# A change to a kernel

A Trainium2 kernel in Tile. Each change is traced through the code before it is run; then its result is given, and at the end why.

## The inputs

From the reference program:

~~~python
D_MODEL = 1024
BATCH = 1
SEQ = 256
DEPTH = 2
CTX_LEN = 256
GRID_W = 64
N_MOD = 9
EPS = 1e-6
FFN_RESIDUAL = 0.5
D_FF = 2816
HEAD_DIM = 64
ROPE_PAIRS = HEAD_DIM // 4
ROPE_THETA = 10000.0
BLOCK = 128
A_HEADS = 8
A_KV = 2
WINDOW = 128
B_HEADS = 8
B_KV = 2
C_HEADS = 4
C_HEAD_DIM = 128
C_CONV = 5
MLSTM_CHUNK = 64
F_BIAS_LO = 3.0
F_BIAS_HI = 6.0
A_WIDTH = A_HEADS * HEAD_DIM
A_KV_WIDTH = A_KV * HEAD_DIM
B_WIDTH = B_HEADS * HEAD_DIM
B_KV_WIDTH = B_KV * HEAD_DIM
C_WIDTH = C_HEADS * C_HEAD_DIM
BRANCH_WIDTH = 512
N_BRANCH = 3
IN_SIZES = (A_WIDTH, A_KV_WIDTH, A_KV_WIDTH, B_WIDTH, B_KV_WIDTH, B_KV_WIDTH, C_WIDTH, C_WIDTH, C_WIDTH, C_WIDTH, 4 * C_HEADS, N_BRANCH * D_MODEL)
IN_WIDTH = sum(IN_SIZES)
kernel_name = 'hybrid_diffusion_trunk'
_drawn_inputs = setup_inputs
def setup_inputs(seed: int = 0) -> dict:
    key = jax.random.key(seed)
    ks = jax.random.split(key, 20)
    f32 = jnp.float32
    def nrm(k, shape, scale):
        return jax.random.normal(k, shape, f32) * scale
    L = DEPTH
    i_bias = nrm(ks[15], (L, 2, C_HEADS), 0.1)
    f_bias = jnp.linspace(F_BIAS_LO, F_BIAS_HI, C_HEADS, dtype=f32) + nrm(ks[16], (L, 2, C_HEADS), 0.1)
    return {
        'x': nrm(ks[0], (BATCH, SEQ, D_MODEL), 1.0),
        'c': nrm(ks[1], (BATCH, D_MODEL), 1.0),
        'ctx': nrm(ks[2], (BATCH, CTX_LEN, D_MODEL), 1.0),
        'c_ctx': nrm(ks[3], (D_MODEL,), 1.0),
        'w_ada': nrm(ks[4], (L, D_MODEL, N_MOD * D_MODEL), 0.5 * D_MODEL ** -0.5),
        'b_ada': nrm(ks[5], (L, N_MOD * D_MODEL), 0.01),
        'norm_g': 1.0 + nrm(ks[6], (L, 6, D_MODEL), 0.02),
        'ffn_w_gate': nrm(ks[7], (L, 2, D_MODEL, D_FF), D_MODEL ** -0.5),
        'ffn_w_up': nrm(ks[8], (L, 2, D_MODEL, D_FF), D_MODEL ** -0.5),
        'ffn_w_down': nrm(ks[9], (L, 2, D_FF, D_MODEL), D_FF ** -0.5),
        'w_in': nrm(ks[10], (L, D_MODEL, IN_WIDTH), D_MODEL ** -0.5),
        'attn_sink': nrm(ks[11], (L, A_HEADS), 0.5),
        'qk_norm_g': 1.0 + nrm(ks[12], (L, 2, HEAD_DIM), 0.02),
        'conv_w': nrm(ks[13], (L, C_CONV, 2 * C_WIDTH), C_CONV ** -0.5),
        'conv_b': nrm(ks[14], (L, 2 * C_WIDTH), 0.01),
        'mlstm_gate_b': jnp.stack([i_bias, f_bias], axis=2).reshape(L, 4 * C_HEADS),
        'mlstm_norm_g': 1.0 + nrm(ks[17], (L, C_WIDTH), 0.02),
        'w_branch': nrm(ks[18], (L, N_BRANCH, BRANCH_WIDTH, D_MODEL), BRANCH_WIDTH ** -0.5),
        'w_out': nrm(ks[19], (L, D_MODEL, D_MODEL), D_MODEL ** -0.5),
    }
def setup_inputs(seed=0):
    import zlib
    import numpy as np
    out = dict(_drawn_inputs(seed))
    spreads = {}
    factors = {'norm_g': 3.604,
     'attn_sink': 8.0,
     'qk_norm_g': 8.0,
     'conv_b': 50.845,
     'mlstm_norm_g': 7.449}
    for name, (base, spread) in spreads.items():
        noise = np.random.default_rng([zlib.crc32(name.encode()), seed]).standard_normal(out[name].shape)
        drawn = base * np.exp(spread * noise) if base else spread * noise
        out[name] = __import__('jax').numpy.asarray(drawn.astype(out[name].dtype))
    for name, factor in factors.items():
        out[name] = (out[name] * factor).astype(out[name].dtype)
    return out
~~~

## The kernel

This version passes the check below. Parts that the changes do not touch are left out, as marked.

~~~python
import math
from contextlib import ExitStack
import numpy as np
import concourse.bass as bass
import concourse.tile as tile
from concourse import mybir
from concourse._compat import with_exitstack
F32 = mybir.dt.float32
F32R = mybir.dt.float32r
I32 = mybir.dt.int32
AF = mybir.ActivationFunctionType
ALU = mybir.AluOpType
AX = mybir.AxisListType
P = 128
D = 1024
NK = 8
# ... lines 17 to 23 stand in the diff
M_SCALE = 128.0 ** -0.5
RSQRT_SEED = 1597463007.0
C_QA, C_KA, C_VA, C_QB, C_KB, C_VB, C_QM, C_KM, C_VM, C_OM, C_GM, C_GL = (
    0, 512, 640, 768, 1280, 1408, 1536, 2048, 2560, 3072, 3584, 3600)
FWD_BLK = {2: 0, 3: 1, 0: 2, 1: 3}
BWD_BLK = {3: 0, 2: 1, 1: 2, 0: 3}
SEQ_TB = ({b: t for t, b in FWD_BLK.items()}, {b: t for t, b in BWD_BLK.items()})
# ... lines 31 to 43 stand in the diff
        pool = lambda name, bufs, **kw: ctx.enter_context(tc.tile_pool(name=name, bufs=bufs, **kw))
        self.cp = pool("const", 1)
        self.lp = pool("layer", 1)
        self.sp = pool("slots", N_SLOT)
        self.wp = pool("weights", N_HI)
        self.tp = pool("tmp", 2)
        self.pp = pool("psum", 8, space=bass.MemoryType.PSUM)
# ... lines 51 to 54 left out
    def nm(self, s):
        self.uid += 1
        return f"{s}_{self.uid}"
    def psum(self):
        return self.pp.tile([P, 512], F32, tag="ps", name=self.nm("ps"))
    def slot(self, shape, dt=F32):
        return self.sp.tile(shape, dt, tag="slot", name=self.nm("slot"))
    def t512(self, shape=None, dt=F32):
        return self.tp.tile(shape or [P, 512], dt, tag="t512", name=self.nm("t5"), bufs=7)
    def t1024(self, shape=None):
        return self.tp.tile(shape or [P, 1024], F32, tag="t1024", name=self.nm("t10"), bufs=3)
    def small(self, n=16):
        return self.tp.tile([P, n], F32, tag="small", name=self.nm("sm"), bufs=16)
    def unit_src(self, key):
        a, kind = self.a, key[0]
        if kind == "ada":
            _, l, g, k, pr = key
            c0 = g * 2048 + pr * 1024
            return a["w_ada"][l, k * P:(k + 1) * P, c0:c0 + 1024], (1024,), False
        if kind == "gu":
            _, l, i, f, w = key
            return a["w_gu"][l, i, f, w], (NK, P), True
        if kind == "down":
            _, l, i, n, fs = key
            f0, nf = fs[0], len(fs)
            src = a["w_down"][l, i, f0 * P:(f0 + nf) * P, n * 512:(n + 1) * 512]
            return src.rearrange("(f p) c -> p f c", p=P), (nf, 512), True
        if kind == "tok":
            _, l, name, ks, n = key
            src = a["w_" + name][l, ks[0] * P:(ks[-1] + 1) * P, :]
            return src.rearrange("(k p) c -> p k c", p=P), (len(ks), n), True
        if kind == "fm":
            _, l, j = key
            return a["w_fm"][l, j], (NK, P), True
        if kind == "br":
            _, l, n, jp = key
            return a["w_br"][l, n, jp], (4, 256), True
        if kind == "out":
            _, l, n, ks = key
# ... lines 94 to 96 left out
    def dma_unit(self, key):
        src, shape, split = self.unit_src(key)
        n = int(np.prod(shape))
        raw = self.wp.tile([P, n], F32, tag="raw", name=self.nm("raw"), bufs=N_RAW)
# ... lines 101 to 103 left out
    def cvt_unit(self, st):
        raw, shape, split = st
# ... lines 106 to 108 left out
        hi = self.wp.tile([P, n], F32R, tag="hi", name=self.nm("hi"))
        lo = self.wp.tile([P, n], F32R, tag="lo", name=self.nm("lo"))
# ... lines 111 to 114 left out
    def run_tasks(self, tasks):
        keys = [k for ks, _ in tasks for k in ks]
        raws, ready = {}, {}
        nd = ncv = pos = 0
        for ks, fn in tasks:
            use = pos + len(ks)
            want = min(len(keys), use + LA_CVT)
            while ncv < want:
                while nd <= ncv:
                    raws[nd] = self.dma_unit(keys[nd])
                    nd += 1
                ready[ncv] = self.cvt_unit(raws.pop(ncv))
                ncv += 1
            while nd < min(len(keys), ncv + LA_DMA):
                raws[nd] = self.dma_unit(keys[nd])
                nd += 1
            fn([ready.pop(i) for i in range(pos, use)])
            pos = use
    def split(self, hi, lo, src):
        self.nc.scalar.activation(out=hi, in_=src, func=AF.Copy)
        self.nc.vector.tensor_tensor(out=lo, in0=src, in1=hi.bitcast(F32), op=ALU.subtract)
    def mm3(self, out, lh, ll, rh, rl, start, stop):
        mm = self.nc.tensor.matmul
        mm(out, lh, rh, start=start, stop=False)
        mm(out, lh, rl, start=False, stop=False)
        mm(out, ll, rh, start=False, stop=stop)
    def copy(self, out, in_):
        self.flip ^= 1
        if self.flip:
            self.nc.scalar.activation(out=out, in_=in_, func=AF.Copy)
# ... lines 145 to 161 stand in the diff
        nc, a, cp = self.nc, self.a, self.cp
        def load(name, shape, src):
            t = cp.tile(shape, F32, name=name)
            nc.scalar.dma_start(t, src)
            return t
        self.sc = load("sc", [P, NK, 32], a["cT"])
# ... lines 168 to 174 left out
        self.X = [cp.tile([P, 2, D], F32, name=f"X{s}") for s in range(2)]
        for s, nme in enumerate(("x", "ctx")):
            nc.scalar.dma_start(self.X[s], a[nme].rearrange("(b p) d -> p b d", p=P))
        nc.scalar.activation(out=self.sc, in_=self.sc, func=AF.Silu)
    def load_layer(self, name, shape, src, bufs=1):
# ... lines 180 to 182 left out
    def ada_consts(self, l):
        lp = self.lp
        self.L[l] = dict(
            ngT=self.load_layer("ngT", [P, 6, NK], self.a["ngT"][l], 2),
            modT=lp.tile([P, 18, 4, 2], F32, tag="modT", name=self.nm("modT"), bufs=2),
            A=lp.tile([P, 3, NK, 2], F32, tag="Amod", name=self.nm("Amod"), bufs=2),
            rows={})
    def mixer_consts(self, l):
# ... lines 191 to 196 left out
        self.mgT = load("mgT", [P, 4], a["mgT"][l])
# ... lines 198 to 203 left out
        for w in range(2):
            cg = lp.tile([P, 2, 64], F32, tag=f"cosg{w}", name=self.nm("cosg"))
            sg = lp.tile([P, 2, 64], F32, tag=f"sing{w}", name=self.nm("sing"))
# ... lines 207 to 214 left out
    def ada_tasks(self, l, g):
# ... lines 216 to 218 left out
        st = {}
        out = []
        def mk(k):
            def fn(units):
                if k == 0:
                    if g == 0:
                        self.ada_consts(l)
                    st["ps"] = self.psum()
                ps = st["ps"]
                for j in range(nj):
                    u = units[j // 2]
                    nc.tensor.matmul(ps[32 * j:32 * j + 32, :], self.sc[:, k, :],
                                     u[:, (j % 2) * 512:(j % 2) * 512 + 512],
                                     start=(k == 0), stop=False, skip_group_check=True)
                if k == NK - 1:
                    bt = self.t512([18, 512])
                    nc.scalar.dma_start(bt, self.a["b_ada"][l])
                    for j in range(nj):
                        c = 4 * g + j
                        nc.tensor.matmul(ps[32 * j:32 * j + 32, :], self.ident[:18, c:c + 1].to_broadcast([18, 32]), bt,
                                         start=False, stop=True, skip_group_check=True)
                    self.ada_finish(self.L[l], g, nj, ps)
# ... lines 241 to 244 left out
    def ada_finish(self, M, g, nj, ps):
# ... lines 246 to 249 left out
        if g in (1, 2, 4):
            k = (1, 2, 4).index(g)
            h = 64 * (k % 2)
            if k % 2 == 0:
                M["rows"][k // 2] = self.lp.tile([P, 512], F32, tag=f"grow{k // 2}", name=self.nm("grow"))
            nc.vector.tensor_copy(M["rows"][k // 2][h:h + 64], ps[h:h + 64])
        pt = self.psum()
# ... lines 257 to 259 left out
        nc.vector.tensor_copy(M["modT"][:, 4 * g:4 * g + nj], src)
        for k in range(3):
            cb = 2 * (3 * k + 1)
            if cb // 4 == g:
                A = M["A"][:, k].rearrange("p (c i) s -> p c i s", c=2)
                ng = M["ngT"][:, 2 * k, :].rearrange("p (c i) -> p c i", c=2)
                for s in range(2):
                    nc.vector.scalar_tensor_tensor(out=A[:, :, :, s], in0=M["modT"][:, cb:cb + 2, :, s], scalar=1.0,
                                                   in1=ng, op0=ALU.add, op1=ALU.mult)
    def gate_task(self, l, k, weight, streams):
        nc = self.nc
        def fn(_):
            rows = self.L[l]["rows"][k // 2]
            ngb = self.t1024()
            nc.scalar.dma_start(ngb, self.a["norm_g"][l, 2 * k + 1].partition_broadcast(P))
            G = self.slot([P, 2, D])
            h0 = 64 * (k % 2)
            for s in streams:
                for h in range(2):
                    r = h0 + 32 * h + s
                    ps = self.psum()
                    nc.tensor.matmul(ps, self.ident[h0:h0 + 64, r:r + 1].to_broadcast([64, P]),
                                     rows[h0:h0 + 64, :], start=True, stop=True)
                    nc.vector.scalar_tensor_tensor(out=G[:, s, h * 512:(h + 1) * 512], in0=ps, scalar=weight,
                                                   in1=ngb[:, h * 512:(h + 1) * 512], op0=ALU.mult, op1=ALU.mult)
                self.Gt[s] = G[:, s, :]
        return [([], fn)]
    def prenorm(self, l, k, s, st):
        nc = self.nc
        M = self.L[l]
        if "hi" not in st:
            st["hi"] = [self.slot([P, 4, T], F32R) for _ in range(2)]
            st["lo"] = [self.slot([P, 4, T], F32R) for _ in range(2)]
        ss = self.small()
        X = self.X[s]
        for b in range(2):
            junk = self.t1024()
            nc.scalar.activation(out=junk, in_=X[:, b, :], func=AF.Square, accum_out=ss[:, b:b + 1])
        r = self.rsqrt(ss[:, :2], 2, 1.0 / D)
        xn = []
        for b in range(2):
            t = self.t1024()
            nc.scalar.activation(out=t, in_=X[:, b, :], func=AF.Copy, scale=r[:, b:b + 1])
            xn.append(t)
        for c2 in range(4):
            pt = self.psum()
            for ci in range(2):
                c = 2 * c2 + ci
                for b in range(2):
                    o = ci * 256 + b * P
                    nc.tensor.transpose(pt[:, o:o + P], xn[b][:, c * P:(c + 1) * P], self.ident)
            h = self.t512()
# ... lines 312 to 320 stand in the diff
            dl = st["lo"][c // 4][:, c % 4:c % 4 + 2, s * 256:s * 256 + 256]
            self.split(dh, dl, hv)
    def post_evac(self, st, ps, tb, n, add):
        nc = self.nc
        if "Y" not in st:
            st["Y"] = {}
        s, b = tb // 2, tb % 2
        if s not in st["Y"]:
            st["Y"][s] = self.slot([P, 2, D])
        y = st["Y"][s][:, b, n * 512:(n + 1) * 512]
        if add:
            nc.vector.tensor_tensor(out=y, in0=ps, in1=y, op=ALU.add)
        else:
            self.copy(y, ps)
    def post_half(self, st, tb, n):
        nc = self.nc
        s, b = tb // 2, tb % 2
        if "ss" not in st:
            st["ss"] = {}
        if s not in st["ss"]:
            st["ss"][s] = self.tp.tile([P, 4], F32, tag="pss", name=self.nm("pss"), bufs=4)
        y = st["Y"][s][:, b, n * 512:(n + 1) * 512]
        junk = self.t512()
        nc.scalar.activation(out=junk, in_=y, func=AF.Square, accum_out=st["ss"][s][:, 2 * n + b:2 * n + b + 1])
        nc.vector.tensor_tensor(out=y, in0=y, in1=self.Gt[s][:, n * 512:(n + 1) * 512], op=ALU.mult)
    def post_finish(self, st, s):
        nc = self.nc
        sq = self.small()
        ss = st["ss"][s]
        nc.vector.tensor_tensor(out=sq[:, :2], in0=ss[:, 0:2], in1=ss[:, 2:4], op=ALU.add)
        r = self.rsqrt(sq[:, :2], 2, 1.0 / D)
# ... lines 352 to 414 stand in the diff
        out = []
# ... lines 416 to 426 stand in the diff
                        self.mm3(ds[tb][:, :n], lh, ll, u[0][:, x, :], u[1][:, x, :], k == 0, k == NK - 1)
                    if gi == ngroups - 1:
# ... lines 429 to 434 stand in the diff
        cb = cos[:, tb, :].unsqueeze(1).to_broadcast([P, nh, 64])
        h3 = lambda x: x.rearrange("p (h d) -> p h d", d=64)
        v.tensor_tensor(out=h3(t), in0=h3(src), in1=cb, op=ALU.mult)
        h5 = lambda x: x.rearrange("p (h x w r) -> p h x w r", x=2, w=2, r=16)
        sq = sin[:, tb, :].rearrange("p (x w r) -> p x w r", x=2, w=2)
        for w in range(2):
            sb = sq[:, :, w, :].unsqueeze(1).to_broadcast([P, nh, 2, 16])
            v.tensor_tensor(out=h5(dst)[:, :, :, w, :], in0=h5(src)[:, :, :, 1 - w, :], in1=sb, op=ALU.mult)
        v.tensor_tensor(out=dst, in0=dst, in1=t, op=ALU.add)
    def headnorm(self, dst, src, nh):
        nc = self.nc
        sq = self.t512()[:, :nh * 64]
        nc.scalar.activation(out=sq, in_=src, func=AF.Square)
        ss = self.small()
        nc.vector.tensor_reduce(out=ss[:, :nh], in_=sq.rearrange("p (h d) -> p h d", d=64), axis=AX.X, op=ALU.add)
        r = self.rsqrt(ss[:, :nh], nh, 1.0 / 64)
        nc.vector.tensor_tensor(out=dst.rearrange("p (h d) -> p h d", d=64), in0=src.rearrange("p (h d) -> p h d", d=64),
                                in1=r.unsqueeze(2).to_broadcast([P, nh, 64]), op=ALU.mult)
    def qk_finish(self, src, nh, tb, branch, w, dst):
        nc = self.nc
        n = nh * 64
        q = self.t512()[:, :n]
# ... lines 457 to 461 left out
        else:
            xn = self.t512()[:, :n]
# ... lines 464 to 466 left out
            else:
                g = self.gqk[:, w, :].unsqueeze(1).to_broadcast([P, nh, 64])
                nc.vector.tensor_tensor(out=q.rearrange("p (h d) -> p h d", d=64),
                                        in0=xn.rearrange("p (h d) -> p h d", d=64), in1=g, op=ALU.mult)
        pt = self.psum()
        nch = n // P
# ... lines 473 to 479 stand in the diff
        qtb = [2 * s + b for s in qs for b in range(2)]
        W = 256 * len(qs)
        out = [([], lambda _: self.mixer_consts(l))]
        R = {}
        def kk(tb, ps):
            if "kT" not in R:
                kv = self.slot([P, 2048])
# ... lines 487 to 490 left out
        def vv(tb, ps):
# ... lines 492 to 495 left out
        def qq(x):
            def f(tb, ps):
                if f"q{x}" not in R:
                    R[f"q{x}"] = self.slot([P, 4, T])
                self.qk_finish(ps, 8, tb, x, 0, R[f"q{x}"][:, :, tb * P:(tb + 1) * P])
            return f
        def vm(tb, ps):
            if "vm" not in R:
                R["vm"] = self.slot([P, 4, 4, 129])
                nc.vector.memset(R["vm"][:, :, :, 128:129], 1.0)
            self.copy(R["vm"][:, tb, :, 0:128], ps.rearrange("p (h d) -> p h d", h=4))
        def om(tb, ps):
# ... lines 508 to 522 stand in the diff
        out += self.tok_tasks(l, "om", 512, 2, qtb, ms, om)
        out += mrg[2]
        out += self.gate_task(l, 1, 1.0, qs)
# ... lines 526 to 536 stand in the diff
                            self.mm3(ds["ps"][tb], lh, ll, u[0][:, x, :], u[1][:, x, :], k == 0, k == NK - 1)
                        if last:
                            self.post_evac(st, ds["ps"][tb], tb, n, False)
                            self.post_half(st, tb, n)
                            if n == 1 and tb % 2 == 1:
# ... lines 542 to 550 stand in the diff
        W = 512 if (need_ctx or c >= 4) else 256
        def fn(units):
            u = units[0]
            if f"cv{c // 4}" not in R:
                R[f"cv{c // 4}"] = self.slot([P, 4, T])
            ps = self.psum()
            for k in range(NK):
                self.mm3(ps[:, :W], u[0][:, k, :], u[1][:, k, :], ms["hi"][k // 4][:, k % 4, :W],
                         ms["lo"][k // 4][:, k % 4, :W], k == 0, k == NK - 1)
            o = R[f"cv{c // 4}"][:, c % 4, :W].rearrange("p (s t) -> p s t", t=256)
            x = ps[:, :W].rearrange("p (s t) -> p s t", t=256)
            nc.vector.tensor_scalar(out=o, in0=x, scalar1=self.convw[:, c, 2:3], scalar2=self.convb[:, c:c + 1],
                                    op0=ALU.mult, op1=ALU.add)
            for d in (-2, -1, 1, 2):
                a, b = max(0, -d), 256 - max(0, d)
                nc.vector.scalar_tensor_tensor(out=o[:, :, a:b], in0=x[:, :, a + d:b + d], scalar=self.convw[:, c, 2 + d:3 + d],
                                               in1=o[:, :, a:b], op0=ALU.mult, op1=ALU.add)
        return ([("fm", l, c)], fn)
    def silu_task(self, R, need_ctx):
        nc = self.nc
        def fn(_):
            for g in range(2):
                W = 512 if (need_ctx or g == 1) else 256
                for h in range(2):
                    t = R[f"cv{g}"][:, 2 * h:2 * h + 2, :W]
                    nc.scalar.activation(out=t, in_=t, func=AF.Silu)
        return [([], fn)]
    def put_y(self, R, n, tb, y):
        nc = self.nc
        if n < 2 and f"y{n}" not in R:
            R[f"y{n}"] = self.slot([P, 4, T])
        if n == 2 and "yh2" not in R:
            R["yh2"] = self.slot([P, 4, T], F32R)
            R["yl2"] = self.slot([P, 4, T], F32R)
        pt = self.psum()
        for c in range(4):
            nc.tensor.transpose(pt[:, c * P:(c + 1) * P], y[:, c * P:(c + 1) * P], self.ident)
        v = pt.rearrange("p (c t) -> p c t", c=4)
        sl = slice(tb * P, (tb + 1) * P)
        if n < 2:
            self.copy(R[f"y{n}"][:, :, sl], v)
        else:
            y = self.t512([P, 4, P])
            nc.vector.tensor_tensor(out=y, in0=v, in1=self.mgT.unsqueeze(2).to_broadcast([P, 4, P]), op=ALU.mult)
            self.split(R["yh2"][:, :, sl], R["yl2"][:, :, sl], y)
    def attn_steps(self, x, qtb, R):
        nc, v = self.nc, self.nc.vector
        items = [(tb, c, s) for tb in qtb for c in range(4) for s in range(2)]
        blk, E, ET = {}, {}, {}
        def score(i):
# ... lines 601 to 606 left out
            B = blk[tb]
# ... lines 608 to 624 left out
        def trans(i):
            tb, c, s = items[i]
            nkb = 4 if tb < 2 else 2
            pt = self.psum()
# ... lines 629 to 633 left out
        def pv(i):
# ... lines 635 to 637 left out
            B = blk[tb]
# ... lines 639 to 660 left out
        def mk(i):
            def fn(_):
                if i < n:
                    score(i)
                if 0 <= i - 2 < n:
                    trans(i - 2)
                if 0 <= i - 3 < n:
                    pv(i - 3)
# ... lines 669 to 672 left out
    def mgate_steps(self, R):
# ... lines 674 to 697 left out
        def rows(_):
# ... lines 699 to 709 left out
            for b in range(4):
                sl = slice(b * P, (b + 1) * P)
# ... lines 712 to 717 left out
            for (i, j) in PAIRS:
# ... lines 719 to 721 left out
                else:
                    v.tensor_scalar(out=o, in0=KR[:, 4 + PAIR_IX[i - 1, j], :], scalar1=b_r[:, i * P - 1:i * P],
                                    scalar2=None, op0=ALU.add)
            R["KR"], R["m_r"] = KR, m_r
        def cols(_):
            KR, m_r = R.pop("KR"), R.pop("m_r")
            ps = self.psum()
# ... lines 729 to 733 left out
            ps2 = self.psum()
            nc.tensor.matmul(ps2[:, :144], self.anti, Z.rearrange("p q r -> p (q r)"), start=True, stop=True)
            ZN = self.lp.tile([P, 18, 8], F32, tag="ZN", name=self.nm("ZN"))
            v.tensor_copy(ZN[:, :, 0:4], Z[:, :, 0:4])
            v.tensor_copy(ZN[:, :, 4:8], ps2[:, :144].rearrange("p (q r) -> p q r", r=8)[:, :, 4:8])
            em = self.lp.tile([P, 4, 8], F32, tag="em", name=self.nm("em"))
            nc.scalar.activation(out=em, in_=ZN[:, 14:18, :], func=AF.Exp, scale=-1.0)
            R["Z"], R["ZN"], R["em"] = Z, ZN, em
        return [([], logsig), ([], rows), ([], cols)]
    def small3(self, shape, tag):
# ... lines 744 to 750 stand in the diff
            return [j for j in (2, 3, 0, 1) if b[j] <= b[tb]]
        def scores(i):
            s, h = items[i]
            C = ctxs[i] = {}
            js = [2, 3, 0, 1] if s == 0 else [2, 3]
            C["js"] = js
            qb = self.psum()
# ... lines 758 to 766 left out
            for n, j in enumerate(js):
                if n % 2 == 0:
                    C["S"].append(self.psum())
                nc.tensor.matmul(C["S"][n // 2][:, (n % 2) * 256:(n % 2) * 256 + 256], R["cv1"][:, h, j * P:(j + 1) * P],
                                 R["cv0"][:, h, s * 256:s * 256 + 256], start=True, stop=True)
            C["W"] = []
            for dr in range(2):
                pairs = [(b, j) for b in range(2) for j in jset(dr, 2 * s + b)]
                Wt = self.t1024([P, len(pairs), P])
                for n, (b, j) in enumerate(pairs):
                    tb = 2 * s + b
                    src = qb[:, dr * 256 + b * P:dr * 256 + b * P + P]
                    if j == tb:
                        v.tensor_tensor(out=Wt[:, n, :], in0=src, in1=self.mask[:, dr, :], op=ALU.add)
                        src = Wt[:, n, :]
                    px = 4 + PAIR_IX[BLK[dr][tb], BLK[dr][j]]
                    nc.scalar.activation(out=Wt[:, n, :], in_=src, func=AF.Exp,
                                         bias=R["ZN"][:, px, 4 * dr + h:4 * dr + h + 1])
                    m = js.index(j)
                    sv = C["S"][m // 2][:, (m % 2) * 256 + b * P:(m % 2) * 256 + b * P + P]
                    v.scalar_tensor_tensor(out=Wt[:, n, :], in0=sv, scalar=M_SCALE, in1=Wt[:, n, :],
                                           op0=ALU.mult, op1=ALU.mult)
                C["W"].append((pairs, Wt))
        def nums(i):
            s, h = items[i]
# ... lines 792 to 799 stand in the diff
                    mine = [(n, j) for n, (bb, j) in enumerate(pairs) if bb == b]
                    for q, (n, j) in enumerate(mine):
                        nc.tensor.matmul(ps[:, dr * 129:dr * 129 + 129], Wt[:, n, :], R["vm"][:, j, h, :],
                                         start=(q == 0), stop=(q == len(mine) - 1))
                r = self.small()
                for dr in range(2):
                    den = ps[:, dr * 129 + 128:dr * 129 + 129]
                    v.scalar_tensor_tensor(out=r[:, dr:dr + 1], in0=den, scalar=-1.0,
                                           in1=R["em"][:, BLK[dr][tb], 4 * dr + h:4 * dr + h + 1],
# ... lines 809 to 815 stand in the diff
        def mk(i):
            def fn(_):
                if i < n:
                    scores(i)
                if i >= 1:
                    nums(i - 1)
            return ([], fn)
# ... lines 823 to 852 stand in the diff
                    R.setdefault("uhi", []).append(self.slot([P, 4, W], F32R))
                    R.setdefault("ulo", []).append(self.slot([P, 4, W], F32R))
                gu = units[0]
                if j % 2 == 0:
                    st["br"] = units[1]
                bu = st["br"]
                pg = self.psum()
                for k in range(NK):
                    self.mm3(pg[:, :W], gu[0][:, k, :], gu[1][:, k, :], ms["hi"][k // 4][:, k % 4, :W],
                             ms["lo"][k // 4][:, k % 4, :W], k == 0, k == NK - 1)
                pz = self.psum()
                c0 = (j % 2) * P
                for k in range(4):
                    self.mm3(pz[:, :W], bu[0][:, k, c0:c0 + P], bu[1][:, k, c0:c0 + P], R[f"yh{n}"][:, k, :W],
                             R[f"yl{n}"][:, k, :W], k == 0, k == 3)
                g = self.t512()[:, :W]
                nc.scalar.activation(out=g, in_=pg[:, :W], func=AF.Sigmoid)
                u = R["u"][j // 4][:, j % 4, :]
                if n == 0:
                    v.tensor_tensor(out=u, in0=pz[:, :W], in1=g, op=ALU.mult)
                else:
                    v.tensor_tensor(out=g, in0=pz[:, :W], in1=g, op=ALU.mult)
                    v.tensor_tensor(out=u, in0=u, in1=g, op=ALU.add)
                if n == 2:
                    self.split(R["uhi"][j // 4][:, j % 4, :], R["ulo"][j // 4][:, j % 4, :], u)
            keys = [("fm", l, 8 + 8 * n + j)]
            if j % 2 == 0:
                keys.append(("br", l, n, j // 2))
            return (keys, fn)
        return [mk(j) for j in range(8)]
def weave(a, b, head=0, tail=0):
    n = len(a) - head - tail
    out, q = list(a[:head]), 0
    for i, t in enumerate(a[head:head + n]):
        out.append(t)
        want = (i + 1) * len(b) // n
        out += b[q:want]
        q = want
    return out + a[head + n:]
@with_exitstack
def kernel_body(ctx: ExitStack, tc: tile.TileContext, a: dict, out: bass.AP):
    B = Builder(ctx, tc, a)
    nc = tc.nc
    subs = []
    for l in range(2):
# ... lines 898 to 926 stand in the diff
    f = {k: np.asarray(v) for k, v in inp.items()}
    c = np.ascontiguousarray
    a = {}
    a["x"] = c(f["x"].reshape(256, D))
    a["ctx"] = c(f["ctx"].reshape(256, D))
    cT = np.zeros((P, NK, 32), np.float32)
    cT[:, :, 0] = f["c"].reshape(NK, P).T
    cT[:, :, 1] = f["c_ctx"].reshape(NK, P).T
# ... lines 935 to 938 left out
    a["ngT"] = c(f["norm_g"].reshape(2, 6, NK, P).transpose(0, 3, 1, 2))
    gu = np.stack([f["ffn_w_gate"], f["ffn_w_up"]], axis=2)
    a["w_gu"] = c(gu.reshape(2, 2, 2, NK, P, NF, P).transpose(0, 1, 5, 2, 4, 3, 6))
# ... lines 942 to 947 left out
    a["w_kk"] = c(np.concatenate([w[:, :, C_KA:C_KA + 128], w[:, :, C_KB:C_KB + 128]], axis=2))
# ... lines 949 to 991 left out
~~~

## The check

Each version is built for the chip and then run in the instruction-level simulator with its race detector on. The run must end, and the outputs must be finite and agree with the reference within bounds. A version can fail by a data race, a semaphore race, a deadlock, NaN or inf, wrong values, a read of memory that it has not written, or a refusal by the build. The simulator fills memory that was never written with NaN and refuses most reads of bytes that still belong to an earlier tile. Tile gives a tile its slot at its first write; tiles of one tag take their slots in the order in which the code first writes them, while other ready work may be reordered; a deadlock over slots is found when the kernel is built.

## Change 1, to the kernel above

~~~diff
--- before.py
+++ after.py
@@ -17,7 +17,7 @@
 T = 512
 DFF = 2816
 NF = 22
-HF = 11
+FF_PARTS = (8, 7, 7)
 EPS = 1e-6
 NEG = -1.0e30
 ATT_SCALE = 0.125
@@ -31,13 +31,12 @@
 BLK = (FWD_BLK, BWD_BLK)
 PAIRS = [(i, j) for i in range(4) for j in range(i + 1)]
 PAIR_IX = {p: n for n, p in enumerate(PAIRS)}
-N_SLOT = 12
+N_SLOT = 11
 SLOT = 2064
 N_RAW = 4
-N_HI = 4
+N_HI = 5
 LA_DMA = 3
 LA_CVT = 2
-N_EARLY = 4
 class Builder:
     def __init__(self, ctx, tc, a):
         self.tc, self.nc, self.a = tc, tc.nc, a
@@ -145,17 +144,22 @@
         else:
             self.nc.vector.tensor_copy(out, in_)
     def rsqrt(self, ss, n, scale):
-        v, nc = self.nc.vector, self.nc
-        x, y, t = self.small(), self.small(), self.small()
-        x, y, t = x[:, :n], y[:, :n], t[:, :n]
+        v = self.nc.vector
+        x, y, t = (self.small()[:, :n] for _ in range(3))
         v.tensor_scalar(out=x, in0=ss, scalar1=scale, scalar2=EPS, op0=ALU.mult, op1=ALU.add)
         v.tensor_scalar(out=y.bitcast(I32), in0=x.bitcast(I32), scalar1=1, scalar2=None,
                         op0=ALU.logical_shift_right)
+        v.tensor_scalar(out=x, in0=x, scalar1=-0.5, scalar2=None, op0=ALU.mult)
         v.tensor_scalar(out=y.bitcast(I32), in0=y.bitcast(I32), scalar1=-1.0, scalar2=RSQRT_SEED,
                         op0=ALU.mult, op1=ALU.add)
-        for _ in range(4):
-            v.tensor_tensor(out=t, in0=y, in1=y, op=ALU.mult)
-            v.scalar_tensor_tensor(out=t, in0=t, scalar=-0.5, in1=x, op0=ALU.mult, op1=ALU.mult)
+        for _ in range(3):
+            if n <= 2:
+                for i in range(n):
+                    c = slice(i, i + 1)
+                    v.scalar_tensor_tensor(out=t[:, c], in0=y[:, c], scalar=x[:, c], in1=y[:, c], op0=ALU.mult, op1=ALU.mult)
+            else:
+                v.tensor_tensor(out=t, in0=y, in1=y, op=ALU.mult)
+                v.tensor_tensor(out=t, in0=t, in1=x, op=ALU.mult)
             v.scalar_tensor_tensor(out=y, in0=t, scalar=1.5, in1=y, op0=ALU.add, op1=ALU.mult)
         return y
     def consts(self):
@@ -312,9 +316,12 @@
             for ci in range(2):
                 c = 2 * c2 + ci
                 cb, i = 2 * 3 * k + c // 4, c % 4
-                nc.vector.tensor_scalar(out=h[:, ci * 256:ci * 256 + 256], in0=pt[:, ci * 256:ci * 256 + 256],
-                                        scalar1=M["A"][:, k, c, s:s + 1], scalar2=M["modT"][:, cb, i, s:s + 1],
-                                        op0=ALU.mult, op1=ALU.add)
+                o, p = h[:, ci * 256:ci * 256 + 256], pt[:, ci * 256:ci * 256 + 256]
+                sc, sh = M["A"][:, k, c, s:s + 1], M["modT"][:, cb, i, s:s + 1]
+                if ci == 0:
+                    nc.vector.tensor_scalar(out=o, in0=p, scalar1=sc, scalar2=sh, op0=ALU.mult, op1=ALU.add)
+                else:
+                    nc.scalar.activation(out=o, in_=p, func=AF.Identity, scale=sc, bias=sh)
             hv = h.rearrange("p (c t) -> p c t", c=2)
             c = 2 * c2
             dh = st["hi"][c // 4][:, c % 4:c % 4 + 2, s * 256:s * 256 + 256]
@@ -352,63 +359,85 @@
         for b in range(2):
             nc.vector.scalar_tensor_tensor(out=self.X[s][:, b, :], in0=st["Y"][s][:, b, :], scalar=r[:, b:b + 1],
                                            in1=self.X[s][:, b, :], op0=ALU.mult, op1=ALU.add)
-    def ffn_tasks(self, l, i, k, streams, st, done):
+    def ffn_tasks(self, l, i, k, streams, st, pre, done):
         nc = self.nc
         W = 256 * len(streams)
         tbs = [2 * s + b for s in streams for b in range(2)]
         out = []
-        for half in range(2):
+        f0 = 0
+        for part, nf in enumerate(FF_PARTS):
             hs = {}
-            def gu(f, w, half=half, hs=hs):
-                cols = [(0, W)]
-                if half == 0 and 2 * f + w < N_EARLY:
-                    cols = [(256 * s, 256 * s + 256) for s in streams]
+            final = part == len(FF_PARTS) - 1
+            def open_hidden(hs):
+                if "hi" not in hs:
+                    hs["hi"] = [self.slot([P, 4, W], F32R) for _ in range(2)]
+                    hs["lo"] = [self.slot([P, 4, W], F32R) for _ in range(2)]
+            def mms(ps, u, a, b):
+                for kk in range(NK):
+                    hh, hl = st["hi"][kk // 4][:, kk % 4, a:b], st["lo"][kk // 4][:, kk % 4, a:b]
+                    self.mm3(ps[:, a:b], u[0][:, kk, :], u[1][:, kk, :], hh, hl, kk == 0, kk == NK - 1)
+            def act(hs, f, w, ps):
+                if w == 0:
+                    hs["sg"] = self.t512()
+                    nc.scalar.activation(out=hs["sg"][:, :W], in_=ps[:, :W], func=AF.Silu)
+                    return
+                hid = hs.pop("sg")
+                nc.vector.tensor_tensor(out=hid[:, :W], in0=ps[:, :W], in1=hid[:, :W], op=ALU.mult)
+                self.split(hs["hi"][f // 4][:, f % 4, :], hs["lo"][f // 4][:, f % 4, :], hid[:, :W])
+            def gu(f, w, hs=hs):
                 def fn(units):
-                    if "hi" not in hs:
-                        hs["hi"] = [self.slot([P, 4, W], F32R) for _ in range(3)]
-                        hs["lo"] = [self.slot([P, 4, W], F32R) for _ in range(3)]
-                    u = units[0]
+                    open_hidden(hs)
                     ps = self.psum()
-                    for a, b in cols:
-                        for kk in range(NK):
-                            hh, hl = st["hi"][kk // 4][:, kk % 4, a:b], st["lo"][kk // 4][:, kk % 4, a:b]
-                            self.mm3(ps[:, a:b], u[0][:, kk, :], u[1][:, kk, :], hh, hl, kk == 0, kk == NK - 1)
-                    if w == 0:
-                        hs["sg"] = self.t512()
-                        nc.scalar.activation(out=hs["sg"][:, :W], in_=ps[:, :W], func=AF.Silu)
-                        return
-                    hid = hs.pop("sg")
-                    nc.vector.tensor_tensor(out=hid[:, :W], in0=ps[:, :W], in1=hid[:, :W], op=ALU.mult)
-                    self.split(hs["hi"][f // 4][:, f % 4, :], hs["lo"][f // 4][:, f % 4, :], hid[:, :W])
+                    mms(ps, units[0], 0, W)
+                    act(hs, f, w, ps)
                 return fn
-            for f in range(HF):
-                out += [([("gu", l, i, half * HF + f, w)], gu(f, w)) for w in range(2)]
-            if half == 1:
+            def early(units, hs=hs):
+                open_hidden(hs)
+                pss = [self.psum() for _ in units]
+                for s in streams:
+                    if s:
+                        pre(s)
+                    for n, u in enumerate(units):
+                        mms(pss[n], u, 256 * s, 256 * s + 256)
+                for n in range(len(units)):
+                    act(hs, n // 2, n % 2, pss[n])
+            first = 0
+            if part == 0 and len(streams) > 1:
+                first = 2
+                out.append(([("gu", l, i, f, w) for f in range(first) for w in range(2)], early))
+            for f in range(first, nf):
+                out += [([("gu", l, i, f0 + f, w)], gu(f, w)) for w in range(2)]
+            if final:
                 out += self.gate_task(l, k, 0.5, streams)
-            groups = [((0, 1),), ((2, 3),), ((4, 5),), ((6, 7), (8, 9), (10,))]
+            groups = [tuple(range(x, min(x + 2, nf))) for x in range(0, nf, 2)]
+            groups = [tuple(groups)] if final else [(g,) for g in groups]
             for n in range(2):
                 ds = {}
-                def down(gs, last, half=half, n=n, hs=hs, ds=ds):
+                def down(gs, first, last, part=part, nf=nf, n=n, hs=hs, ds=ds, final=final):
                     def fn(units):
-                        if "ps" not in ds:
+                        if first:
                             ds["ps"] = {tb: self.psum() for tb in tbs}
                         for tb in tbs:
                             o = (tb - tbs[0]) * P
                             for u, fs in zip(units, gs):
                                 for x, f in enumerate(fs):
                                     lh, ll = hs["hi"][f // 4][:, f % 4, o:o + P], hs["lo"][f // 4][:, f % 4, o:o + P]
-                                    self.mm3(ds["ps"][tb], lh, ll, u[0][:, x, :], u[1][:, x, :], f == 0, f == HF - 1)
+                                    self.mm3(ds["ps"][tb], lh, ll, u[0][:, x, :], u[1][:, x, :], f == 0, f == nf - 1)
                             if last:
-                                self.post_evac(st, ds["ps"][tb], tb, n, half == 1)
-                                if half == 1:
+                                self.post_evac(st, ds["ps"][tb], tb, n, part > 0)
+                                if final:
                                     self.post_half(st, tb, n)
                                     if n == 1 and tb % 2 == 1:
                                         self.post_finish(st, tb // 2)
                                         done(tb // 2)
                     return fn
-                for gs in groups:
-                    keys = [("down", l, i, n, tuple(half * HF + f for f in fs)) for fs in gs]
-                    out.append((keys, down(gs, gs == groups[-1])))
+                gsn = groups
+                if final and n == 0:
+                    gsn = [(g,) for g in groups[0]]
+                for gs in gsn:
+                    keys = [("down", l, i, n, tuple(f0 + f for f in fs)) for fs in gs]
+                    out.append((keys, down(gs, gs == gsn[0], gs == gsn[-1])))
+            f0 += nf
         return out
     def tok_tasks(self, l, name, n, kper, tbs, ms, evac):
         ds = {}
@@ -416,11 +445,11 @@
         ngroups = NK // kper
         def mk(gi):
             ks = tuple(range(gi * kper, (gi + 1) * kper))
-            def fn(units):
+            def fn(units, only=None):
                 u = units[0]
-                if gi == 0:
-                    ds.update({tb: self.psum() for tb in tbs})
-                for tb in tbs:
+                for tb in only or tbs:
+                    if gi == 0:
+                        ds[tb] = self.psum()
                     for x, k in enumerate(ks):
                         lh = ms["hi"][k // 4][:, k % 4, tb * P:(tb + 1) * P]
                         ll = ms["lo"][k // 4][:, k % 4, tb * P:(tb + 1) * P]
@@ -429,6 +458,14 @@
                         evac(tb, ds[tb][:, :n])
             return ([("tok", l, name, ks, n)], fn)
         return [mk(g) for g in range(ngroups)]
+    def by_stream(self, tasks, pre):
+        def fn(units):
+            for s in range(2):
+                if s:
+                    pre(s)
+                for u, (_, t) in zip(units, tasks):
+                    t([u], [2 * s, 2 * s + 1])
+        return [([k for ks, _ in tasks for k in ks], fn)]
     def rope(self, dst, src, nh, tb, cos, sin):
         v = self.nc.vector
         t = self.t512()[:, :nh * 64]
@@ -473,7 +510,7 @@
         for c in range(nch):
             nc.tensor.transpose(pt[:, c * P:(c + 1) * P], q[:, c * P:(c + 1) * P], self.ident)
         self.copy(dst, pt[:, :n].rearrange("p (c t) -> p c t", c=nch))
-    def mixer_tasks(self, l, need_ctx, ms, done):
+    def mixer_tasks(self, l, need_ctx, ms, pre, done):
         nc = self.nc
         st = {}
         qs = [0, 1] if need_ctx else [0]
@@ -508,15 +545,17 @@
             g = self.t512()
             nc.scalar.activation(out=g, in_=ps, func=AF.Sigmoid)
             self.mlstm_readout(R, tb, g)
-        out += self.tok_tasks(l, "kk", 256, 4, range(4), ms, kk)
-        out += self.tok_tasks(l, "vvg", 272, 4, range(4), ms, vv)
-        out += self.tok_tasks(l, "vm", 512, 2, range(4), ms, vm)
+        out += self.by_stream(self.tok_tasks(l, "kk", 256, 4, range(4), ms, kk), pre)
+        out += self.tok_tasks(l, "vvg", 272, 2, range(4), ms, vv)
         out += weave(self.tok_tasks(l, "qa", 512, 2, qtb, ms, qq(0)), self.mgate_steps(R))
         out += self.tok_tasks(l, "qb", 512, 2, qtb, ms, qq(1))
         conv = [self.conv_task(l, c, ms, R, need_ctx) for c in range(8)]
         mrg = [self.merge_tasks(l, n, ms, R, qs) for n in range(3)]
         out += self.attn_steps(0, qtb, R)
+        out += self.split_y(R, 0, W)
         out += weave(mrg[0], self.attn_steps(1, qtb, R))
+        out += self.split_y(R, 1, W)
+        out += self.tok_tasks(l, "vm", 512, 2, range(4), ms, vm)
         out += conv
         out += self.silu_task(R, need_ctx)
         out += weave(mrg[1], self.mlstm_steps(R, qs))
@@ -526,11 +565,11 @@
         for n in range(2):
             ds = {}
             def wout(ks, last, n=n, ds=ds):
-                def fn(units):
+                def fn(units, only=None):
                     u = units[0]
                     if "ps" not in ds:
                         ds["ps"] = {tb: self.psum() for tb in qtb}
-                    for tb in qtb:
+                    for tb in only or qtb:
                         for x, k in enumerate(ks):
                             lh = R["uhi"][k // 4][:, k % 4, tb * P:(tb + 1) * P]
                             ll = R["ulo"][k // 4][:, k % 4, tb * P:(tb + 1) * P]
@@ -542,9 +581,17 @@
                                 self.post_finish(st, tb // 2)
                                 done(tb // 2)
                 return fn
+            tasks = []
             for g in range(4):
                 ks = (2 * g, 2 * g + 1)
-                out.append(([("out", l, n, ks)], wout(ks, g == 3)))
+                tasks.append(([("out", l, n, ks)], wout(ks, g == 3)))
+            if n == 1:
+                def tail(units, tasks=tasks):
+                    for tb in qtb:
+                        for u, (_, t) in zip(units, tasks):
+                            t([u], [tb])
+                tasks = [([k for ks, _ in tasks for k in ks], tail)]
+            out += tasks
         return out
     def conv_task(self, l, c, ms, R, need_ctx):
         nc = self.nc
@@ -744,7 +791,7 @@
         return self.lp.tile(shape, F32, tag="s3" + tag, name=self.nm("s3"))
     def mlstm_steps(self, R, qs):
         nc, v = self.nc, self.nc.vector
-        items = [(s, h) for s in qs for h in range(4)]
+        items = [(s, h) for h in range(4) for s in qs]
         ctxs = {}
         def jset(dr, tb):
             b = BLK[dr]
@@ -792,8 +839,6 @@
             C = ctxs.pop(i)
             for b in range(2):
                 tb = 2 * s + b
-                if "hm" not in R:
-                    R["hm"] = self.slot([P, 4, 512])
                 ps = self.psum()
                 for dr in range(2):
                     pairs, Wt = C["W"][dr]
@@ -809,7 +854,7 @@
                                            op0=ALU.mult, op1=ALU.max)
                     v.tensor_tensor(out=r[:, dr:dr + 1], in0=den, in1=r[:, dr:dr + 1], op=ALU.max)
                 v.reciprocal(out=r[:, :2], in_=r[:, :2])
-                hm = R["hm"][:, tb, h * P:(h + 1) * P]
+                hm = R["cv0"][:, h, tb * P:(tb + 1) * P]
                 v.tensor_scalar(out=hm, in0=ps[:, 0:P], scalar1=r[:, 0:1], scalar2=None, op0=ALU.mult)
                 v.scalar_tensor_tensor(out=hm, in0=ps[:, 129:129 + P], scalar=r[:, 1:2], in1=hm, op0=ALU.mult, op1=ALU.add)
         n = len(items)
@@ -823,30 +868,32 @@
         return [mk(i) for i in range(n + 1)]
     def mlstm_readout(self, R, tb, gate):
         nc, v = self.nc, self.nc.vector
-        hm = R["hm"][:, tb, :]
-        junk = self.t512()
+        hm = R["cv0"][:, :, tb * P:(tb + 1) * P]
+        junk, y = self.t512([P, 4, P]), self.t512()
         ss = self.small()
         nc.scalar.activation(out=junk, in_=hm, func=AF.Square)
-        v.tensor_reduce(out=ss[:, :4], in_=junk.rearrange("p (h d) -> p h d", h=4), axis=AX.X, op=ALU.add)
+        v.tensor_reduce(out=ss[:, :4], in_=junk, axis=AX.X, op=ALU.add)
         r = self.rsqrt(ss[:, :4], 4, 1.0 / P)
         for h in range(4):
             sl = slice(h * P, (h + 1) * P)
-            v.scalar_tensor_tensor(out=hm[:, sl], in0=hm[:, sl], scalar=r[:, h:h + 1], in1=gate[:, sl],
+            v.scalar_tensor_tensor(out=y[:, sl], in0=hm[:, h, :], scalar=r[:, h:h + 1], in1=gate[:, sl],
                                    op0=ALU.mult, op1=ALU.mult)
-        self.put_y(R, 2, tb, hm)
+        self.put_y(R, 2, tb, y)
+    def split_y(self, R, n, W):
+        def fn(_):
+            y = R.pop(f"y{n}")
+            R[f"yh{n}"] = self.slot([P, 4, T], F32R)
+            R[f"yl{n}"] = self.slot([P, 4, T], F32R)
+            for h in range(2):
+                sl = (slice(None), slice(2 * h, 2 * h + 2), slice(0, W))
+                self.split(R[f"yh{n}"][sl], R[f"yl{n}"][sl], y[sl])
+        return [([], fn)]
     def merge_tasks(self, l, n, ms, R, qs):
         nc, v = self.nc, self.nc.vector
         W = 256 * len(qs)
         st = {}
         def mk(j):
             def fn(units):
-                if n < 2 and j == 0:
-                    y = R.pop(f"y{n}")
-                    R[f"yh{n}"] = self.slot([P, 4, T], F32R)
-                    R[f"yl{n}"] = self.slot([P, 4, T], F32R)
-                    for h in range(2):
-                        sl = (slice(None), slice(2 * h, 2 * h + 2), slice(0, W))
-                        self.split(R[f"yh{n}"][sl], R[f"yl{n}"][sl], y[sl])
                 if n == 0 and j == 0:
                     R["u"] = [self.slot([P, 4, W]) for _ in range(2)]
                 if n == 2 and j % 4 == 0:
@@ -898,29 +945,30 @@
         subs += [("ffn", l, 0), ("mix", l, 1), ("ffn", l, 2)]
     streams = lambda n: [0] if n == 5 else [0, 1]
     states = [{} for _ in subs]
+    def pre(n):
+        return lambda s: B.prenorm(subs[n][1], subs[n][2], s, states[n])
     def done(n):
         def go(s):
             if n == 5:
-                if s == 0:
-                    nc.sync.dma_start(out.rearrange("(b p) d -> p b d", p=P), B.X[0])
-            elif s in streams(n + 1):
-                B.prenorm(subs[n + 1][1], subs[n + 1][2], s, states[n + 1])
+                nc.sync.dma_start(out.rearrange("(b p) d -> p b d", p=P), B.X[0])
+            elif s == 0:
+                pre(n + 1)(0)
         return go
     B.consts()
     tasks = B.ada_tasks(0, 0)
-    tasks.append(([], lambda _: [B.prenorm(0, 0, s, states[0]) for s in range(2)]))
+    tasks.append(([], lambda _: pre(0)(0)))
     for n, (kind, l, k) in enumerate(subs):
         if kind == "mix":
-            tasks += B.mixer_tasks(l, l == 0, states[n], done(n))
+            tasks += B.mixer_tasks(l, l == 0, states[n], pre(n), done(n))
             continue
-        sub = B.ffn_tasks(l, k // 2, k, streams(n), states[n], done(n))
+        sub = B.ffn_tasks(l, k // 2, k, streams(n), states[n], pre(n), done(n))
         side = []
         if k == 0:
             for g in range(1, 5):
                 side += B.ada_tasks(l, g)
         elif l == 0:
             side = B.ada_tasks(1, 0)
-        tasks += weave(sub, side, 4, 6)
+        tasks += weave(sub, side, 4, 8)
     B.run_tasks(tasks)
 _OUT_SHAPE = (256, 1024)
 def _layout(inp):
~~~

### Trace

1. The hunks, in diff order.
   - Constants: `FF_PARTS`, `N_SLOT` 12→11, `N_HI` 4→5, `N_EARLY` gone.
   - `rsqrt`: tag `small`, x pre-scaled, 3 iterations.
   - `prenorm`: half of each `pt` bank goes to ScalarE.
   - `ffn_tasks`: three parts, an `early` task of 4 units, a final down task of 4 units.
   - `tok_tasks`/`by_stream`: an `only` argument and `pre`.
   - `mixer_tasks`: kk by stream, vvg at kper 2, `split_y`, vm moved, `tail` for wout.
   - mlstm: item order, hm kept in `cv0`, readout into a new t512 tile.
   - `kernel_body`: `pre`, `done`, weave tail 8.

2. Space. A slot is at most 4·4·129·4 = 8256 bytes, so one fewer saves 8256. The widest weight unit shown was vvg at 4·272·4 = 4352 bytes and is now 4096. The hi and lo tags go from 2·4·4352 = 34816 to 2·5·4096 = 40960, which is +6144, and raw falls by 1024. The net is about −3100 bytes, so no new shortage.

3. `rsqrt`. The seed shift reads x before `x = -0.5x`, so the bits are those of the unscaled value. For n ≤ 2, t = (y·x)·y with `x[:, c]` a [P,1] fp32 scalar; y = (t+1.5)·y. Newton takes a seed error near 3.4e-2 to 1.8e-3, 5e-6 and then rounding level, so three trips suffice. Vector-to-Vector dependencies through x and t are SBUF tiles that Tile tracks.

4. `prenorm` engines. Could VectorE reading `pt[:, 0:256]` and ScalarE reading `pt[:, 256:512]` collide? The Trainium skill's PSUM page says two engines on one bank and quadrant raise an error, reads included. Both are accesses to one Tile tile in one bank, and Tile serializes same-bank pairs of different engines within a tensor. An ACTIVATE computes func(scale·in + bias) with [P,1] pointers (the ScalarE page), and Identity is cheap table filler; the value equals the Vector form. `split` reads `hv` after both writers.

5. FFN indices. 8+7+7 = 22. Part 0 groups are (0,1)…(6,7); parts 1 and 2 are (0,1),(2,3),(4,5),(6,). Keys add f0 = 0, 8, 15. `start` is f == 0 and `stop` f == nf−1; hidden tiles hold f//4 in 0..1, two tiles each. `post_evac` adds for part > 0, and `post_half` runs in the final part only, so sums of squares see the complete y. For final n=0, `gsn` splits the tuple into four single tasks, so `first` and `last` fall on different tasks; for n=1 both are true on the one task. `hs`, `nf`, `final`, `part` are bound as defaults.

6. `early` in PSUM. Four banks are filled at columns 0:256, then `pre(1)` runs, then 256:512 with a new start. The second start clears bits over the whole bank, but the first group has already stopped and nothing adds to it again; its data stay. Four banks plus the transposes' `pt` stay within 8. Are the sums complete before `act`? Its reads of `ps[:, :W]` follow both groups.

7. Weight tags with 4 units. `want = use + 2` converts 6 units while hi and lo hold 5. Does unit pos+5 block the task that must free unit pos? Its first write precedes the matmuls in code but nothing in the task reads it. The matmuls need pos..pos+3, which have slots, and `pre(1)` uses t1024, t512, small and psum, none of which waits on hi. Other ready work may pass the conversion, so unit pos is read to the end and freed. The old three-unit group with LA_CVT 2 asked for 5 of 4. The raw of pos+5 merely lingers. No cycle.

8. FFN slots. st is 4, hidden 4, Y 2: 10. The gate's G makes 11. At part 1's first hidden write, old hidden tiles are finished by downs that need nothing new. In the last task, `done(0)` creates the next st (4) while hidden 4, G 1 and Y[1] live, Y[0] being finished by `post_finish(0)`: 10. Fits 11.

9. Mixer slots. st 4, kv 1, q0, q1, y0: 8. At `split_y` 0, q0 is finished: st 4, kv, q1, y0, yh0, yl0 = 9; y0 goes, 8. During merge 0 with attention 1: u0, u1, y1 give 11 exactly. The old code had vm as well and 12 slots, so the count agrees with its constant. Then kv, q1, yh0, yl0 go: st 4, u 2, y1 = 7; yh1, yl1 give 9, minus y1 8; vm 9; cv0, cv1 11. With hm inside cv0 there is no twelfth. For merge 2: st 4, u 2, yh2, yl2, uhi0, ulo0 = 10; u0 ends with the split at j=3, and the second pair at j=4 makes 11. Then wout: 4 + G + Y 2 = 7, and the next st at `done(0)` after Y[0] ends gives 10.

10. hm over `cv0`. Does nums destroy q still to be read? `scores(i)` reads `R["cv0"][:, h, s*256:s*256+256]`, only its own (s,h). `nums(i-1)` writes `[:, h, tb*P:(tb+1)*P]` with tb = 2s+b, only the (s,h) of item i−1, whose score matmuls come earlier in code. For i=1 of two streams: scores (1,0) reads 256:512 of h=0 while nums (0,0) writes 0:256. The last trip is nums alone. K comes from `cv1`. Tile orders the overwrite behind the read. Readout takes [P,4,P], reduces to [P,4], and writes y in h·128 order, which `put_y` expects. With one stream, tb 0,1 cover the 256 written columns.

11. mlstm Wt tiles. Items still take two t1024 tiles each, and scores(i) precedes nums(i−1), with 3 buffers, as the order within a step is unchanged. Alternating s means item banks of 3 and 2 (qb plus S), no more than two s=0 items in a row needed. nums(i−1) does not depend on item i.

12. Streams and first writes. `done` now prepares only stream 0; stream 1 is prepared by `early` (two-stream FFN) or `by_stream` (mixer). kk for blocks 0,1 reads columns 0:256, then `pre(1)`, then blocks 2,3; vvg and later follow. The single-stream last FFN skips `early` and reads 0:256 only. X[1] is final by `post_finish(1)`, earlier in code. `ds[tb]` is created per tb at gi == 0 inside both stream passes. vm precedes conv and mlstm, its only reader shown. `split_y` pops y0 or y1 after every put.

13. Weave tail 8 on an FFN: the last 8 tasks are 2 gu, gate, 4 downs, 1 down. All ada side tasks come before, so rows[0] exists for the gate, and A and modT for the next `pre`. wout `tail` binds the old list as a default before `tasks` is rebound; each tb runs g=0..3 and `last` evacuates it, with n=0 halves already done.

14. Weighing. No step leads to a fault. The riskiest new access is hm written into `cv0` while slots sit at exactly 11; the line `items = [(s, h) for h in range(4) for s in qs]` with per-(s,h) blocks closes the first, and moving vm past attention closes the second. A residual doubt is slot use in omitted lines. The forecast is that the version passes.

Verdict before the run: it passes the check (chance of passing: 85 in 100).

### Result

The version passed the check.

## Why change 1 passed

A near version deadlocked:

~~~text
DeadlockException: Deadlock detected!
Tile mgT_2339_13517 (needed by I-13518, InstDMACopy from kernel.py::185) is waiting for a slot of tag 'mgT' of pool 'layer' (bufs=1); all of that tag's slots are held by mgT_499_3082.
Tile slot_1183_6080 (needed by I-6082, InstTensorTensor from kernel.py::134) is waiting for a slot of tag 'slot' of pool 'slots' (bufs=11); all of that tag's slots are held by slot_1141_5749, slot_1145_5779, slot_1162_5924, slot_1182_6079, slot_469_2935, slot_470_2936, slot_471_2937, slot_472_2938, slot_884_4688, slot_885_4689, slot_962_5012.
[cut]
~~~

From that version to this one:

~~~diff
--- before.py
+++ after.py
@@ -553,5 +553,7 @@
         mrg = [self.merge_tasks(l, n, ms, R, qs) for n in range(3)]
         out += self.attn_steps(0, qtb, R)
+        out += self.split_y(R, 0, W)
         out += weave(mrg[0], self.attn_steps(1, qtb, R))
+        out += self.split_y(R, 1, W)
         out += self.tok_tasks(l, "vm", 512, 2, range(4), ms, vm)
         out += conv
@@ -878,4 +880,13 @@
                                    op0=ALU.mult, op1=ALU.mult)
         self.put_y(R, 2, tb, y)
+    def split_y(self, R, n, W):
+        def fn(_):
+            y = R.pop(f"y{n}")
+            R[f"yh{n}"] = self.slot([P, 4, T], F32R)
+            R[f"yl{n}"] = self.slot([P, 4, T], F32R)
+            for h in range(2):
+                sl = (slice(None), slice(2 * h, 2 * h + 2), slice(0, W))
+                self.split(R[f"yh{n}"][sl], R[f"yl{n}"][sl], y[sl])
+        return [([], fn)]
     def merge_tasks(self, l, n, ms, R, qs):
         nc, v = self.nc, self.nc.vector
@@ -884,11 +895,4 @@
         def mk(j):
             def fn(units):
-                if n < 2 and j == 0:
-                    y = R.pop(f"y{n}")
-                    R[f"yh{n}"] = self.slot([P, 4, T], F32R)
-                    R[f"yl{n}"] = self.slot([P, 4, T], F32R)
-                    for h in range(2):
-                        sl = (slice(None), slice(2 * h, 2 * h + 2), slice(0, W))
-                        self.split(R[f"yh{n}"][sl], R[f"yl{n}"][sl], y[sl])
                 if n == 0 and j == 0:
                     R["u"] = [self.slot([P, 4, W]) for _ in range(2)]
~~~

The place nearest to breaking is the `slot` tag, now 11 tiles, around the second merge. In the passing version `self.split_y(R, 1, W)` runs before vm and conv. At that point st 4, u 2 and y1 make 7, and yh1 and yl1 make 9. Releasing y1 leaves 8, and vm, cv0 and cv1 then make exactly 11.

The near version has vm after attention too, but it splits y1 at `if n < 2 and j == 0:` in the first task of merge 1, after `conv` has opened cv0 and cv1. Then st 4, u 2, y1, vm, cv0 and cv1 make 10, and yh1 is the 11th. yl1 needs a 12th, while y1 cannot be released because the subtract that writes yl1 still reads it.

The message shows this: slot_1183, first written by an InstTensorTensor, the `subtract` in `split`, waits on 11 holders. These are likely 469 to 472 st, 884 and 885 u, 962 y1, 1141 vm, 1145 cv0, 1162 cv1 and 1182 yh1. The mgT wait likely follows from it: layer 0's mgT is still to be read by `put_y`.

The rule, a slot at first write, comes from the stated check; that y1's slot is still held here while the `subtract` reads it fits the message. The y0 split already came first in the weave, so its move is likely inert.

On a chip. No chip run of this version is shown, and a pass in the simulator leaves that open.

The trace in hindsight. The forecast was right. Step 9 decided it: 7, then 9, then 8, then 9 with vm and 11 with cv0 and cv1 all recount correctly.

Step 14 is false where it says "moving vm past attention closes the second". The near version has vm after the attention too and still needs a 12th slot. What the near version lacked is `split_y(R, 1, W)` placed before vm and conv, for merge 1. By the count, moving vm keeps merge 0 at 11, but no run without that move is shown.

Step 12's "`split_y` pops y0 or y1 after every put" rests on left-out attention lines. Step 7's claim that the lookahead may wait while the four-unit group runs was open, and the pass settles it for the build. The doubt about slots in omitted lines is settled in the same way. Step 14 also credits the new order in `items`, but the per-(s,h) blocks alone keep hm off unread parts of `cv0`, in either order. Step 11's "Alternating s" holds only in layer 0: in layer 1 `qs` is [0], so all four items have s=0.

To carry over. When a slot pool shrinks to its exact peak, count live tiles at the moment of each hi/lo split, where the source still holds its slot, in the order in which the tasks first write. Check that the split comes before later long-lived tiles such as vm, cv0 and cv1.
